# A change to a kernel

A Trainium2 kernel in raw Bass. Each change is traced through the code before it is run; then its result is given, and at the end why.

## The inputs

From the reference program:

~~~python
D_MODEL = 1024
BATCH = 1
SEQ = 512
DEPTH = 2
DEC_BATCH = 8
DEC_SEQ = 4
PAST_LEN = 2048
PAGE_SIZE = 128
N_EVEN = (DEPTH + 1) // 2
N_ODD = DEPTH // 2
HEAD_DIM = 64
A_HEADS = 8
A_KV_HEADS = 2
A_GROUP = A_HEADS // A_KV_HEADS
A_Q_W = A_HEADS * HEAD_DIM
A_KV_W = A_KV_HEADS * HEAD_DIM
WINDOW = 128
N_BUCKETS = 32
MAX_DISTANCE = 128
SG_GROUPS = 4
SG_GROUP_DIM = 128
SG_WIDTH = SG_GROUPS * SG_GROUP_DIM
CHUNK = 128
IN_EVEN = A_Q_W + 2 * A_KV_W + 2 * SG_WIDTH
MIX_EVEN = A_Q_W + SG_WIDTH
C_WIDTH = 512
CONV_WIDTH = 3
MLA_HEADS = 8
NOPE_DIM = 64
ROPE_DIM = 32
V_DIM = 64
Q_LORA = 768
KV_LORA = 256
ROPE_THETA = 10000.0
MLA_BLOCK = 128
IN_ODD = 3 * C_WIDTH + Q_LORA + KV_LORA + ROPE_DIM
MIX_ODD = C_WIDTH + MLA_HEADS * V_DIM
D_FF = 2816
EPS = 1e-6
NEG = -1e30
kernel_name = 'hybrid_swa_sgu_conv_mla_decoder_step'
~~~

The reference program's inputs, by name, type and shape:

~~~text
x_prompt: float32 [1, 512, 1024]
x_sample: float32 [8, 4, 1024]
cache_swa_k: float32 [1, 8, 128, 2, 64]
cache_swa_v: float32 [1, 8, 128, 2, 64]
state_conv: float32 [1, 8, 2, 512]
cache_mla_ckv: float32 [1, 160, 128, 256]
cache_mla_kpe: float32 [1, 160, 128, 32]
page_table: int32 [8, 16]
rel_bias: float32 [32, 8]
ffn1_norm: float32 [2, 1024]
ffn1_w_gate: float32 [2, 1024, 2816]
ffn1_w_up: float32 [2, 1024, 2816]
ffn1_w_down: float32 [2, 2816, 1024]
mix_norm: float32 [2, 1024]
ffn2_norm: float32 [2, 1024]
ffn2_w_gate: float32 [2, 1024, 2816]
ffn2_w_up: float32 [2, 1024, 2816]
ffn2_w_down: float32 [2, 2816, 1024]
even_w_in: float32 [1, 1024, 1792]
even_w_out: float32 [1, 1024, 1024]
attn_sinks: float32 [1, 8]
sgu_ln_g: float32 [1, 512]
sgu_ln_b: float32 [1, 512]
sgu_w: float32 [1, 4, 128, 128]
sgu_b: float32 [1, 4, 128]
odd_w_in: float32 [1, 1024, 2592]
odd_w_out: float32 [1, 1024, 1024]
conv_w: float32 [1, 3, 512]
mla_q_norm: float32 [1, 768]
mla_w_uq: float32 [1, 768, 768]
mla_kv_norm: float32 [1, 256]
mla_w_uk: float32 [1, 256, 8, 64]
mla_w_uv: float32 [1, 256, 8, 64]
final_norm: float32 [1024]
~~~

## The kernel

This version passes the check below. Parts that the changes do not touch are left out, as marked.

~~~python
from contextlib import ExitStack
import numpy as np
import concourse.bass as bass
from concourse import mybir
F32 = mybir.dt.float32
F32R = mybir.dt.float32r
I32 = mybir.dt.int32
ACT = mybir.ActivationFunctionType
ALU = mybir.AluOpType
AX = mybir.AxisListType.X
P = 128
D = 1024
SEQ = 512
DB, DS = 8, 4
# ... lines 15 to 20 stand in the diff
FT = D_FF // P // CHUNKS
EPS = 1e-6
NEG = -1e30
HD = 64
HEADS = 8
GROUP = 4
WIN = 128
BUCKETS = 32
BLOCKS = SEQ // WIN
SGW = 512
SGT = SGW // P
CT = 4
Q_LORA = 768
QT = Q_LORA // P
KV_LORA = 256
KT = KV_LORA // P
NOPE, ROPE, VD = 64, 32, 64
QK = NOPE + ROPE
PAGES = 16
PAGE = 128
N_POOL = 160
GROUPS = 2
GB = DB // GROUPS
ROWS = PAGES // 4
ALL_ROWS = GROUPS * ROWS
K_SLOTS = 6
V_SLOTS = 10
HEAD_SLOTS = 4
ROW_AT = {0: 2, 2: 3, 3: 4, 5: 5, 6: 6}
MLA_SCALE = float(QK) ** -0.5
SWA_SCALE = float(HD) ** -0.5
EVEN_IN = 14
K_TILE, V_TILE, Q_TILE, U_TILE = 4, 5, 6, 10
UNITS = ((1, 0), (2, 0), (0, None), (1, 1), (2, 1), ("sample", None), (3, 0), (3, 1))
SAMPLE = 5
FIRST_UNIT = 8
ODD_IN = 3 * CT + QT + KT + 1
# ... lines 58 to 67 left out
N_NORMS = 7
def stat(norm):
    return norm + 1 if norm < 5 else norm + 3
def sumsq_steps(norm):
    return DT * norm + (0 if norm < 5 else QT + KT)
def decoder_step(nc, d):
    ctx = ExitStack()
    with ctx:
# ... lines 76 to 99 left out
        up = place("up", [P, T])
        prod = place("prod", [P, T])
        rinv = place("rinv", [P, T])
        rms = place("rms", [P, T])
        square = place("square", [P, T])
        sumsq = place("sumsq", [P, T])
        ident = place("ident", [P, P])
        ones = place("ones", [P, P])
        gains = place("gains", [P, N_NORMS, DT])
        eps = place("eps", [P, 1])
# ... lines 110 to 128 left out
        bias = put("bias", [P, HEADS, 2 * WIN])
# ... lines 130 to 149 left out
        shift = at("shift", [P, SGT, P], F32, sumsq.manual_sbuf_range[0])
# ... lines 151 to 159 left out
        prob = [at(f"prob{s}", PROB, F32, t.manual_sbuf_range[0]) for s, t in enumerate((gate, rms))]
# ... lines 161 to 164 left out
        prob_s = at("prob_s", [P, 2, WIN + DS], F32, rms.manual_sbuf_range[0])
# ... lines 166 to 222 left out
        put = region(up.manual_sbuf_range[0], ident.manual_sbuf_range[0])
        keys[0], keys[1] = put("keys0", KEYS), put("keys1", KEYS)
        o_acc[1] = at("o_acc1", [P, KV_LORA], F32, w_hi[0].manual_sbuf_range[0] + size([P, D]))
# ... lines 226 to 241 left out
        ps = ctx.enter_context(nc.psum_tensor("ps", [P, 8, 512], F32))
        ps_flat = ps[:].rearrange("p b c -> p (b c)")
        acc = [ps[:, 2 * s:2 * s + 2, :] for s in range(2)]
        def sem(name):
            return ctx.enter_context(nc.semaphore(name))
        raw_landed = [sem(f"raw_landed{s}") for s in range(2)]
        w_hi_done = sem("w_hi_done")
        w_lo_done = sem("w_lo_done")
        panel_done = sem("panel_done")
        acc_read = sem("acc_read")
        consts_landed = sem("consts_landed")
        gains_landed = sem("gains_landed")
        eps_set = sem("eps_set")
        first_landed = sem("first_landed")
        first_hi = sem("first_hi")
        first_lo = sem("first_lo")
        first_scaled = sem("first_scaled")
        x_landed = [sem(f"x_landed{s}") for s in range(len(X_PIECES))]
        squared = sem("squared")
        warm_set = sem("warm_set")
        others_added = sem("others_added")
        rel_landed = sem("rel_landed")
        dist_stored = sem("dist_stored")
        even_landed = sem("even_landed")
        cache_landed = sem("cache_landed")
        odd_landed = sem("odd_landed")
        spare_landed = sem("spare_landed")
        table_landed = sem("table_landed")
        keys_landed = [sem(f"keys_landed{s}") for s in range(K_SLOTS)]
        vals_landed = [sem(f"vals_landed{s}") for s in range(V_SLOTS)]
        copied = sem("copied")
        stored = sem("stored")
        stored_even = sem("stored_even")
        stored_odd = sem("stored_odd")
        stored_conv = sem("stored_conv")
        hx_hi_done = sem("hx_hi_done")
        hx_done = sem("hx_done")
        square_done = sem("square_done")
        sumsq_step = sem("sumsq_step")
# ... lines 281 to 286 stand in the diff
        hid_done = sem("hid_done")
        mix_ready = sem("mix_ready")
        mix_hi_done = sem("mix_hi_done")
        mix_done = sem("mix_done")
        step = sem("step")
        dist_ready = sem("dist_ready")
        dist_copied = sem("dist_copied")
        sgu_masked = sem("sgu_masked")
        gelu_done = sem("gelu_done")
        g_turned = sem("g_turned")
        shift_ready = sem("shift_ready")
        shift_done = sem("shift_done")
        sgu_out_done = sem("sgu_out_done")
        v_ln_read = sem("v_ln_read")
        ln_var = sem("ln_var")
        ln_sd_done = sem("ln_sd_done")
        v_ln_done = sem("v_ln_done")
        gate_sum = sem("gate_sum")
        v_turned = sem("v_turned")
        v_tok_done = sem("v_tok_done")
        swa_scored = sem("swa_scored")
        swa_biased = sem("swa_biased")
        swa_max = sem("swa_max")
        swa_exp = sem("swa_exp")
        swa_prob = sem("swa_prob")
        swa_turned = sem("swa_turned")
        swa_copied = sem("swa_copied")
        swa_out = sem("swa_out")
        o_s_copied = sem("o_s_copied")
        o_s_turned = sem("o_s_turned")
        q_bd_ready = sem("q_bd_ready")
        cq_hi_done = sem("cq_hi_done")
        cq_done = sem("cq_done")
        ckv_done = sem("ckv_done")
        q_done = sem("q_done")
        kpe_done = sem("kpe_done")
        kf_ready = sem("kf_ready")
        kf_done = sem("kf_done")
        vm_ready = sem("vm_ready")
        vm_done = sem("vm_done")
        mla_scored = sem("mla_scored")
        mla_max = sem("mla_max")
        mla_exp = sem("mla_exp")
        mla_prob = sem("mla_prob")
        mla_turned = sem("mla_turned")
        mla_copied = sem("mla_copied")
        mla_out = sem("mla_out")
        qa_ready = sem("qa_ready")
        qa_done = sem("qa_done")
        absorbed = sem("absorbed")
        absorb_copied = sem("absorb_copied")
        new_turned = sem("new_turned")
        new_copied = sem("new_copied")
        new_max = sem("new_max")
        new_exp = sem("new_exp")
        scored = [sem(f"scored{b}") for b in range(GB)]
        s_max = sem("s_max")
        s_exp = sem("s_exp")
        s_turned = sem("s_turned")
        s_copied = sem("s_copied")
        s_added = sem("s_added")
        valued = [sem(f"valued{b}") for b in range(GB)]
        o_tok_done = sem("o_tok_done")
        o_turned = sem("o_turned")
        s_out = sem("s_out")
        o_lat_done = sem("o_lat_done")
        y_done = sem("y_done")
        def halves(t2d):
            return t2d.rearrange("p (a b) -> p a b", a=2)
        def acc_of(slot, rows=P):
            return acc[slot][0:rows, :, 0:TH]
        def tile_of(t3d, i):
            return t3d[:, bass.ds(i, 1), :].rearrange("p a t -> p (a t)")
        def swa_halves(n):
            return (1,) if n == 0 else (0, 1)
        def prob_t_of(k):
            return prob_t[k % 2 if k < 4 else 2 + k % 2]
        def unit_heads(k):
            n, pair = UNITS[k]
            if k == SAMPLE:
                return range(2)
            return range(HEADS) if n == 0 else range(GROUP * pair, GROUP * (pair + 1))
        def unit_view(k, t3d):
            return t3d[:].rearrange("p h (a k) -> p (h a) k", a=2) if UNITS[k][0] == 0 else t3d[:]
        def unit_cols(k, count=None):
            return slice(HEADS * (k % 2), HEADS * (k % 2) + (len(unit_heads(k)) if count is None else count))
        FFNS = ((START["f0"], 0, 0), (START["f1"], 1, 2), (START["f2"], 2, 3), (START["f3"], 3, 5))
        S_EVEN, S_ODD = START["even"], START["odd"]
        EVEN_OUT, ODD_UQ = S_EVEN + EVEN_IN, S_ODD + ODD_IN
        ODD_OUT = ODD_UQ + HEADS
        LAST_G, LAST_U = S_EVEN + SGT, S_EVEN + 2 * SGT
        CQ0, CKV0, KPE = S_ODD + 3 * CT, S_ODD + 3 * CT + QT, S_ODD + 3 * CT + QT + KT
        EVEN_PIECES = len(UNITS) + SGT
        ODD_PIECES = CT + HEADS + 1
        EVEN_ORDER = ("unit0", "unit1", "unit2", "unit3", "unit4", "gate0", "unit5", "gate1", "unit6", "gate2", "unit7", "gate3")
        def even_piece(kind, i):
            return EVEN_ORDER.index(f"{kind}{i}")
        CONV_PIECE, MLA_PIECE, MLA_S_PIECE = EVEN_PIECES, EVEN_PIECES + CT, EVEN_PIECES + CT + HEADS
        SWA_TILES, SGU_TILES = list(range(GROUP)), list(range(GROUP, DT))
        CONV_TILES, MLA_TILES = list(range(CT)), list(range(CT, DT))
        TURN_ORDER = [(j, i) for j in range(BLOCKS) for i in range(j, BLOCKS)]
        BY_LENGTH = list(reversed(range(BLOCKS)))
        MLA_BANK = {3: (0, 0), 2: (1, 0), 1: (2, 0), 0: (2, 2 * P)}
        def mla_scores(i, k0=0):
            bank, at0 = MLA_BANK[i]
            return ps[:, bank, at0 + k0 * P:at0 + (i + 1) * P]
        def blocks_ready(k):
            return k + 1 if k < 2 else BLOCKS
        VAL_HOME = [0, 1, 3, 4, 2, 5, 0, 1, 3, 4, 6, 0, 1, 2, 5, 7,
                    3, 4, 6, 8, 9, 2, 5, 7, 3, 4, 6, 8, 2, 5, 7, 9]
        def uses_before(u):
            return VAL_HOME[:u].count(VAL_HOME[u])
# ... lines 399 to 462 left out
        def _(sp):
            def load_panel(n, slot, cols, src, first=False):
                if not first:
                    sp.wait_ge(w_lo_done, n - 1)
                sp.dma_start(raw[slot][:, 0:cols], src).then_inc(raw_landed[slot], 16)
# ... lines 468 to 479 left out
            def load_matrix(start, w, first=0, end=None):
                for t in range(first, w.shape[0] if end is None else end):
# ... lines 482 to 507 left out
            for t in range(DT):
                sp.wait_ge(y_done, t + 1)
                sp.dma_start(d["o_y"][:, t, :], y[:, t, :]).then_inc(stored, 16)
            sp.wait_ge(stored, 16 * DT)
            sp.wait_ge(copied, 32)
            sp.wait_ge(stored_even, 16 * 5)
            sp.wait_ge(stored_conv, 16 * 2)
            sp.wait_ge(stored_odd, 16 * 2)
        @block.tensor
        def _(pe):
            def panel(n, slot, rhs_hi, rhs_lo, tiles, wait_input=None, m=P, begin=True, end=True, token_halves=(0, 1), stop=None, first=False):
                if begin:
                    if not first:
                        pe.wait_ge(w_lo_done, n + 1)
                    if not (isinstance(n, int) and n < 2):
                        pe.wait_ge(acc_read, n - 1)
                for t in tiles:
                    if wait_input is not None:
                        wait_input(t)
                    hi, lo = w_hi[slot][:, t * m:(t + 1) * m], w_lo[slot][:, t * m:(t + 1) * m]
                    for w, r, one in ((hi, rhs_hi, 0), (hi, rhs_lo, 1), (lo, rhs_hi, 2)):
                        for a in token_halves:
                            last = pe.matmul(acc[slot][0:m, a, 0:TH], w, r[:, t, a * TH:(a + 1) * TH],
                                             start=(begin and t == tiles[0] and one == 0),
                                             stop=((end if stop is None else stop) and t == tiles[-1] and one == 2))
                if end:
                    last.then_inc(panel_done, 1)
            def warm_up():
                pe.wait_ge(warm_set, 1)
                for _ in range(WARM_UP):
                    pe.matmul(ps[:, 6, 0:TH], square[:, 0:P], square[:, 0:TH], start=True, stop=True)
            def stats(steps, others=0):
                if steps:
                    pe.wait_ge(sumsq_step, steps)
                else:
                    pe.wait_ge(others_added, 1)
                for a in range(2):
                    last = pe.matmul(ps[:, 4 + a, 0:TH], ones[:], sumsq[:, a * TH:(a + 1) * TH], start=True, stop=not others)
                if others:
                    pe.wait_ge(others_added, others)
# ... lines 548 to 553 stand in the diff
                    done = (f * CHUNKS + c) * FT
                    i0 = 0
                    if c == 0:
                        def split_input(t):
                            if f == 0 and t == 0:
                                pe.wait_ge(first_lo, 1)
                            if f == 0 and t == DT // 2:
                                pe.wait_ge(w_lo_done, 1)
                            pe.wait_ge(hx_done, DT * norm + t + 1)
                        panel(n0, n0 % 2, hx_hi, hx_lo, range(DT), split_input, first=(f == 0))
                        if f:
                            stats(sumsq_steps(norm))
                        panel(n0 + 1, (n0 + 1) % 2, hx_hi, hx_lo, range(DT))
                        if f == 0:
                            panel(2, 0, hx_hi, hx_lo, range(DT // 2), end=False)
                            pe.wait_ge(consts_landed, CONSTS)
                            stats(0)
                            panel(2, 0, hx_hi, hx_lo, range(DT // 2, DT), begin=False)
                            panel(3, 1, hx_hi, hx_lo, range(DT))
                        i0 = 1 if f else 2
                    with pe.Fori(i0, FT) as i:
                        for s in range(2):
                            panel(n0 + 2 * i + s, (n0 + s) % 2, hx_hi, hx_lo, range(DT))
                    if f == 0 and c == 0:
                        by_distance()
                    n1 = n0 + 2 * FT
                    def hidden(t):
                        pe.wait_ge(hid_done, done + t + 1)
                    panel(n1, n1 % 2, hid_hi, hid_lo, range(FT), hidden)
                    panel(n1 + 1, (n1 + 1) % 2, hid_hi, hid_lo, range(FT))
                    with pe.Fori(1, DT // 2) as i:
                        for s in range(2):
                            panel(n1 + 2 * i + s, (n1 + s) % 2, hid_hi, hid_lo, range(FT))
            def mixer_out_begin(start, tiles, pieces, which=(0, 1)):
                pe.wait_ge(mix_done, pieces)
                for t in which:
                    panel(start + t, (start + t) % 2, mix_hi, mix_lo, tiles, end=False)
# ... lines 591 to 599 left out
            def turn_g(tt):
                rows = P if tt < BLOCKS else NS
                if tt == 0:
                    pe.wait_ge(gelu_done, SGT)
                    pe.wait_ge(rms_done, stat(1))
# ... lines 605 to 624 left out
            def gate_shift():
                pe.wait_ge(sgu_masked, 2)
                for g in range(SGT):
                    cols = slice(g * P, (g + 1) * P)
                    pe.matmul(ps[:, 6, cols], ones[0:1, :], sgu_b[:, g, :], start=True, stop=False)
                    pe.matmul(ps[:, 6, cols], ln_b[:, cols], sgu_w[:, g, :], start=False, stop=True)
                    few = slice(g * NS, (g + 1) * NS)
                    pe.matmul(ps[:, 7, few], ones[0:1, :], sgu_bs[:, g, :], start=True, stop=False)
# ... lines 633 to 676 left out
            def unit_turn(k):
# ... lines 678 to 684 left out
                for part in range(2):
# ... lines 686 to 691 left out
                    else:
                        p = unit_view(k, prob[k % 2])
                        for i in range(GROUP):
                            src = p[:, part * GROUP + i, :] if n == 0 else p[:, i, part * WIN:(part + 1) * WIN]
                            last = pe.transpose(ps[:, 6 - part, i * WIN:(i + 1) * WIN], src, ident[:])
# ... lines 697 to 739 left out
            def even():
                def split_input(t):
                    pe.wait_ge(hx_done, DT + t + 1)
                for t in range(EVEN_IN):
# ... lines 744 to 755 left out
                    if t == 0:
                        stats(sumsq_steps(1))
# ... lines 758 to 927 left out
            def attend():
                for h in range(HEADS):
# ... lines 930 to 937 left out
                    if r is not None:
# ... lines 939 to 960 left out
            def odd():
                def split_input(t):
                    pe.wait_ge(hx_done, 4 * DT + t + 1)
                for t in range(ODD_IN):
                    n = S_ODD + t
                    panel(n, n % 2, hx_hi, hx_lo, range(DT), split_input if t == 0 else None)
                    if t == 0:
                        stats(sumsq_steps(4))
                    if n == CKV0:
                        pe.wait_ge(rms_done, stat(4))
                        stats(sumsq_steps(4) + QT)
                for h in range(HEADS):
                    n = ODD_UQ + h
                    def split_cq(t):
                        pe.wait_ge(cq_done, t + 1)
                    panel(n, n % 2, cq_hi, cq_lo, range(QT), split_cq if h == 0 else None)
                    if h == 0:
                        pe.wait_ge(rms_done, stat(4) + 1)
                        stats(sumsq_steps(4) + QT + KT)
                pe.wait_ge(ckv_done, KT)
                nope_keys(0)
                nope_keys(1)
                absorb()
                nope_keys(2)
                absorb_turn()
                nope_keys(3)
                mla_values_of(0)
                mla_values_of(1)
                mla_values_of(2)
                turn_new()
                score_new()
                score_row(0)
                mla_values_of(3)
                turn_new_probs()
                mla_score(0)
                new_values()
                turn_row(0)
                score_row(1)
                value_row(0)
                attend()
                sample_out()
                mixer_out(ODD_OUT, CONV_TILES, MLA_TILES, EVEN_PIECES + ODD_PIECES, token_halves=(1,))
            warm_up()
            ffn(*FFNS[0])
            even()
            ffn(*FFNS[1])
# ... lines 1007 to 1013 stand in the diff
                act.wait_ge(raw_landed[slot], 8 * (n - slot) + 16)
                if not (isinstance(n, int) and n < 2):
                    act.wait_ge(panel_done, n - 1)
                act.activation(w_hi[slot][:, 0:cols], raw[slot][:, 0:cols], ACT.Copy).then_inc(w_hi_done, 1)
            def split_next(n):
                if n + 2 < N_PANELS:
                    split_hi(n + 2, n % 2, panel_cols(n + 2))
            def root(k, terms):
                act.wait_ge(stat_ready, k)
                if k > 1:
                    act.wait_ge(rinv_ready, k - 1)
                act.activation(halves(rms[:]), ps[:, 4:6, 0:TH], ACT.Sqrt, scale=1.0 / terms, bias=eps[:, 0:1])\
                   .then_inc(rms_done, 1)
            def input_hi(norm, m):
                act.activation(tile_of(hx_hi, m), tile_of(x, m), ACT.Copy, scale=gains[:, norm, bass.ds(m, 1)])\
                   .then_inc(hx_hi_done, 1)
            def first_tiles():
                def square(t):
                    act.activation(x_square[t][:], x[:, t, :], ACT.Square).then_inc(squared, 1)
                for t in range(EARLY_SQUARES):
                    square(t)
                act.wait_ge(panel_done, 1)
                act.activation(halves(gate[:]), acc_of(0), ACT.Copy).then_inc(acc_read, 1)
                split_hi(2, 0, DT * P)
                for t in range(EARLY_SQUARES, DT):
                    square(t)
                split_hi(3, 1, DT * P)
                act.activation(halves(up[:]), acc_of(1), ACT.Copy).then_inc(acc_read, 1)
                root(stat(0), D)
                act.activation(prod[:, 0:1], eps[:, 0:1], ACT.Silu)
                split_hi(4, 0, DT * P)
                act.wait_ge(first_scaled, 1)
                act.activation(silu[:], gate[:], ACT.Silu).then_inc(silu_done, 1)
                act.wait_ge(prod_ready, 1)
                act.activation(hid_hi[:, 0, :], prod[:], ACT.Copy).then_inc(hid_hi_done, 1)
                act.wait_ge(acc_read, 3)
                act.activation(silu[:], gate[:], ACT.Silu).then_inc(silu_done, 1)
# ... lines 1051 to 1053 left out
            def ffn(start, f, norm):
                for c in range(CHUNKS):
# ... lines 1056 to 1065 left out
                    if c == 0 and f:
                        root(stat(norm), D)
# ... lines 1068 to 1074 left out
                    def final_input(m):
                        if c == CHUNKS - 1 and norm + 1 < N_NORMS - 1:
# ... lines 1077 to 1090 left out
            def mix_upper(out, src, ready, count):
                act.wait_ge(ready, count)
                act.activation(out, src, ACT.Copy).then_inc(mix_hi_done, 1)
            def unit_exps(k):
# ... lines 1095 to 1100 left out
                for i, p in enumerate(rows):
                    act.activation(p, p, ACT.Exp, bias=nmax[:, c0 + i:c0 + i + 1], accum_out=rsum[:, c0 + i:c0 + i + 1])
# ... lines 1103 to 1134 left out
            def gate_upper(g):
                mix_upper(mix_hi[:, GROUP + g, :], (up if g % 2 else prod)[:], mix_ready, g + 1)
            def even():
                for t in range(EVEN_IN):
                    n = S_EVEN + t
                    if t == 0:
                        root(stat(1), D)
# ... lines 1142 to 1144 left out
                    if t == SGT + 2:
                        act.wait_ge(ln_var, 1)
                        act.activation(ln_sd[:, 0:4], ln_mv[:, 0:4, 1], ACT.Sqrt, bias=eps[:, 0:1])
                        act.activation(ln_sd[0:NS, 4:5], ln_mv[0:NS, 4, 1:2], ACT.Sqrt, bias=eps[0:NS, 0:1]).then_inc(ln_sd_done, 1)
# ... lines 1149 to 1184 left out
            def odd():
                for t in range(ODD_IN):
                    n = S_ODD + t
                    if t == 0:
                        root(stat(4), D)
                    if n == CKV0 + 1:
                        root(stat(4) + 1, Q_LORA)
# ... lines 1192 to 1194 left out
                    if CQ0 <= n < CKV0:
                        c = n - CQ0
                        act.wait_ge(acc_read, n + 1)
                        act.activation(cq_hi[:, c, :], (prod if c % 2 else silu)[:], ACT.Copy, scale=q_gain[:, c:c + 1]).then_inc(cq_hi_done, 1)
                for h in range(HEADS):
                    split_next(ODD_UQ + h)
                    if h == 0:
                        root(stat(4) + 2, KV_LORA)
# ... lines 1203 to 1214 left out
                def exps(h):
                    for k, i in enumerate(BY_LENGTH):
                        act.wait_ge(mla_max, BLOCKS * h + blocks_ready(k))
                        s = i * (i + 1) // 2
                        act.activation(p_mla[:, s:s + i + 1, :].rearrange("p j k -> p (j k)"), mla_scores(i), ACT.Exp,
                                       bias=nmx[:, i:i + 1], scale=MLA_SCALE, accum_out=sm[:, i:i + 1]).then_inc(mla_exp, 1)
# ... lines 1221 to 1228 left out
                def row_exp(r):
# ... lines 1230 to 1235 left out
                    act.activation(s_al[:, g, c:c + 1], s_m[:, g, c - 1:c], ACT.Exp, bias=s_nmx[:, g, c:c + 1], scale=MLA_SCALE)
                    act.activation(p_s[:], ps[:, 5, :], ACT.Exp, bias=s_nmx[:, g, c:c + 1], scale=MLA_SCALE,
# ... lines 1238 to 1243 left out
                for g in range(GROUPS):
                    act.activation(p_n[:, g, :], s_new[:, g, :], ACT.Exp, bias=s_nmx[:, g, 0:1], scale=MLA_SCALE,
# ... lines 1246 to 1254 left out
                for h in range(HEADS):
                    row = ROW_AT.get(h)
                    if h:
                        act.wait_ge(mla_out, h)
                    for c in range(3):
                        act.wait_ge(mla_turned, 3 * h + c + 1)
                        n = min(4, len(TURN_ORDER) - 4 * c)
                        act.activation(p_mla_t[:, 4 * c:4 * c + n, :].rearrange("p s q -> p (s q)"), ps[:, 3, 0:n * P], ACT.Copy)\
                           .then_inc(mla_copied, 1)
                    if h + 1 < HEADS:
                        exps(h + 1)
                    if row is not None:
                        row_copy(row - 1)
                    r = VD * (h % 2)
                    mix_upper(mix_hi[r:r + VD, CT + h // 2, 0:SEQ], ps[r:r + VD, 4, :], mla_out, h + 1)
                    if row is not None:
                        row_exp(row)
                row_copy(ALL_ROWS - 2)
                row_exp(ALL_ROWS - 1)
                row_copy(ALL_ROWS - 1)
                mix_upper(mix_hi[:, CT:2 * CT, SEQ:T], ps[:, 4, 0:CT * NS].rearrange("p (h t) -> p h t", h=CT), s_out, 1)
                mixer_out(ODD_OUT, 4)
            for c in (0, 1, 2, 4):
                x_piece(act, c)
            act.wait_ge(eps_set, 1)
            act.activation(rms[:, 0:1], eps[:, 0:1], ACT.Sqrt)
            act.wait_ge(first_landed, 16)
            act.activation(w_hi[0][:, 0:FIRST], raw[0][:, 0:FIRST], ACT.Copy).then_inc(first_hi, 1)
            act.wait_ge(gains_landed, 16)
            for t in range(DT):
                wait_x(act, t)
                input_hi(0, t)
                if t == 1:
                    act.wait_ge(raw_landed[0], 16)
                    act.activation(w_hi[0][:, FIRST:DT * P], raw[0][:, FIRST:DT * P], ACT.Copy).then_inc(w_hi_done, 1)
            split_hi(1, 1, DT * P)
            ffn(*FFNS[0])
            even()
            ffn(*FFNS[1])
# ... lines 1294 to 1300 stand in the diff
            def link(ins):
                steps[0] += 1
                ins.then_inc(step, 1)
                dve.wait_ge(step, steps[0])
            def split_lo(n, slot, cols):
                dve.wait_ge(w_hi_done, n + 1)
                dve.tensor_tensor(w_lo[slot][:, 0:cols], raw[slot][:, 0:cols], w_hi[slot][:, 0:cols].bitcast(F32),
                                  ALU.subtract).then_inc(w_lo_done, 1)
            def split_next(n):
                if n + 2 < N_PANELS:
                    split_lo(n + 2, n % 2, panel_cols(n + 2))
            def invert(k, out=None):
                dve.wait_ge(rms_done, k)
                dve.reciprocal((rinv if out is None else out)[:], rms[:]).then_inc(rinv_ready, 1)
                dve.wait_ge(rinv_ready, k)
            def scaled(n, out, by, rows=P):
                dve.wait_ge(panel_done, n + 1)
                dve.tensor_tensor(halves(out), acc_of(n % 2, rows), halves(by), ALU.mult).then_inc(acc_read, 1)
            def input_lo(norm, m):
                dve.wait_ge(hx_hi_done, DT * norm + m + 1)
                dve.scalar_tensor_tensor(out=tile_of(hx_lo, m), in0=tile_of(x, m), scalar=gains[:, norm, bass.ds(m, 1)],
                                         in1=tile_of(hx_hi, m).bitcast(F32), op0=ALU.mult, op1=ALU.subtract).then_inc(hx_done, 1)
            def add_to_x(n, slot, m, factor):
                dve.wait_ge(panel_done, n + 1)
                xm = halves(tile_of(x, m))
                dve.scalar_tensor_tensor(out=xm, in0=acc_of(slot), scalar=factor, in1=xm, op0=ALU.mult, op1=ALU.add)\
                   .then_inc(acc_read, 1)
            def mix_lower(piece, out, src, hi):
                dve.wait_ge(mix_hi_done, piece + 1)
                dve.tensor_tensor(out, src, hi.bitcast(F32), ALU.subtract).then_inc(mix_done, 1)
            def first_tiles():
                def add(t):
                    dve.wait_ge(squared, t + 1)
                    total = dve.tensor_tensor(sumsq[:], x_square[0][:] if t == 1 else sumsq[:], x_square[t][:], ALU.add)
                    if t < DT - 1:
                        link(total)
                    else:
                        total.then_inc(others_added, 1)
# ... lines 1339 to 1344 left out
                invert(stat(0))
                dve.wait_ge(acc_read, 2)
                dve.tensor_tensor(gate[:], gate[:], rinv[:], ALU.mult).then_inc(first_scaled, 1)
                split_lo(4, 0, DT * P)
                link(dve.tensor_tensor(up[:], up[:], rinv[:], ALU.mult))
                dve.wait_ge(silu_done, 1)
                dve.tensor_tensor(prod[:], up[:], silu[:], ALU.mult).then_inc(prod_ready, 1)
                dve.wait_ge(panel_done, 3)
                dve.tensor_tensor(halves(gate[:]), acc_of(0), halves(rinv[:]), ALU.mult).then_inc(acc_read, 1)
# ... lines 1354 to 1356 left out
                dve.tensor_tensor(halves(up[:]), acc_of(1), halves(rinv[:]), ALU.mult).then_inc(acc_read, 1)
                dve.wait_ge(silu_done, 2)
                dve.wait_ge(acc_read, 4)
                dve.tensor_tensor(prod[:], up[:], silu[:], ALU.mult).then_inc(prod_ready, 1)
# ... lines 1361 to 1363 left out
            def ffn(start, f, norm):
                for c in range(CHUNKS):
                    n0 = start + c * (2 * FT + DT)
                    h0 = (f * CHUNKS + c) * FT
                    def tile(i, cols):
                        dve.wait_ge(panel_done, n0 + 2 * i + 1)
                        dve.tensor_tensor(halves(gate[:]), acc_of(n0 % 2), halves(rinv[:]), ALU.mult).then_inc(acc_read, 1)
                        split_lo(n0 + 2 * i + 2, n0 % 2, cols)
                        dve.wait_ge(panel_done, n0 + 2 * i + 2)
                        dve.tensor_tensor(halves(up[:]), acc_of((n0 + 1) % 2), halves(rinv[:]), ALU.mult).then_inc(acc_read, 1)
                        dve.wait_ge(silu_done, h0 + i + 1)
                        dve.wait_ge(acc_read, n0 + 2 * i + 2)
                        dve.tensor_tensor(prod[:], up[:], silu[:], ALU.mult).then_inc(prod_ready, 1)
# ... lines 1377 to 1380 left out
                    if c == 0 and f:
                        invert(stat(norm))
# ... lines 1383 to 1392 left out
                    def final_input(m):
                        if c == CHUNKS - 1 and norm + 1 < N_NORMS - 1:
# ... lines 1395 to 1424 left out
            def gated(g):
                out = (up if g % 2 else prod)
# ... lines 1427 to 1439 left out
            def gated_lower(g):
                mix_lower(even_piece("gate", g), mix_lo[:, GROUP + g, :], (up if g % 2 else prod)[:], mix_hi[:, GROUP + g, :])
            def unit_in(k):
# ... lines 1443 to 1457 left out
                else:
# ... lines 1459 to 1461 left out
                    if n == 0:
                        sinks = sink[:, HEADS:2 * HEADS]
                        for two in range(HEADS // 2):
                            to = slice(GROUP * (two % 2) + 2 * (two // 2), GROUP * (two % 2) + 2 * (two // 2) + 2)
                            last = dve.scalar_tensor_tensor(out=p[:, to, :], in0=scores[:, to, :], scalar=SWA_SCALE,
                                                            in1=bias[:, 2 * two:2 * two + 2, WIN:2 * WIN], op0=ALU.mult, op1=ALU.add)
                    else:
                        heads = slice(unit_heads(k).start, unit_heads(k).stop)
                        sinks = sink[:, heads]
                        last = dve.scalar_tensor_tensor(out=p, in0=scores, scalar=SWA_SCALE, in1=bias[:, heads, :], op0=ALU.mult, op1=ALU.add)
# ... lines 1472 to 1477 left out
            def unit_out(k):
# ... lines 1479 to 1486 left out
                link(dve.reciprocal(rden[:, cols], rsum[:, cols]))
# ... lines 1488 to 1505 left out
            def even():
                for t in range(EVEN_IN):
                    n = S_EVEN + t
                    if t == 0:
                        invert(stat(1))
                        dve.wait_ge(even_landed, EVEN_LOADS)
                    scaled(n, pre[:, t, :], rinv[:])
# ... lines 1513 to 1526 left out
                    if t == SGT + 3:
                        dve.wait_ge(ln_sd_done, 1)
                        link(dve.reciprocal(ln_r[:, 0:4], ln_sd[:, 0:4]))
                        link(dve.reciprocal(ln_r[0:NS, 4:5], ln_sd[0:NS, 4:5]))
# ... lines 1531 to 1577 left out
            def rope(t2d):
                r, turned = slice(NOPE, QK), slice(QK, P)
                link(dve.tensor_tensor(silu[r, :], t2d[turned, :], sin[turned, :], ALU.mult))
                link(dve.tensor_tensor(t2d[r, :], t2d[r, :], cos[r, :], ALU.mult))
                return dve.tensor_tensor(t2d[r, :], t2d[r, :], silu[r, :], ALU.add)
            def mark(ins):
                steps[0] += 1
                ins.then_inc(step, 1)
                return steps[0]
# ... lines 1587 to 1602 left out
            def mla_normalise(h):
                inverse = {}
                for k in range(BLOCKS + 1):
                    if k < BLOCKS:
                        i = BY_LENGTH[k]
                        dve.wait_ge(mla_exp, BLOCKS * h + k + 1)
                        inverse[k] = mark(dve.reciprocal(rs[:, i:i + 1], sm[:, i:i + 1]))
# ... lines 1610 to 1637 left out
            def row_add(r):
# ... lines 1639 to 1645 left out
                if c == ROWS:
                    dve.wait_ge(s_added, r + 2)
                    link(dve.reciprocal(s_rs[:, g:g + 1], l))
# ... lines 1649 to 1655 left out
            def odd():
                for t in range(ODD_IN):
                    n = S_ODD + t
                    if t == 0:
                        invert(stat(4))
# ... lines 1661 to 1664 left out
                    if t < 3 * CT:
                        scaled(n, (gate, up, silu)[t % 3][:], rinv[:])
                        split_next(n)
                        dve.wait_ge(acc_read, n + 1)
                        if t % 3 == 1:
                            link(dve.tensor_tensor(conv_z[:, t // 3, 2:SEQ + 2], gate[:, 0:SEQ], up[:, 0:SEQ], ALU.mult))
                            link(dve.tensor_tensor(conv_zs[:, t // 3, :, 2:DS + 2], gate[:, SEQ:T].rearrange("p (b s) -> p b s", b=DB),
                                                   up[:, SEQ:T].rearrange("p (b s) -> p b s", b=DB), ALU.mult))
# ... lines 1673 to 1675 left out
                    elif n < CKV0:
                        c = n - CQ0
                        if c >= 2:
                            dve.wait_ge(square_done, sumsq_steps(4) + c - 1)
                        buf = prod if c % 2 else silu
                        scaled(n, buf[:], rinv[:])
# ... lines 1682 to 1686 left out
                    else:
                        if n == KPE:
                            invert(stat(4) + 1, gate)
                        scaled(n, kpe[:] if n == KPE else ckv[:, n - CKV0, :], rinv[:])
                        split_next(n)
                        if n == KPE:
                            dve.wait_ge(spare_landed, 48)
                            dve.wait_ge(square_done, sumsq_steps(4) + QT)
                            dve.wait_ge(acc_read, n + 1)
                            rope(kpe).then_inc(kpe_done, 1)
                for h in range(HEADS):
# ... lines 1698 to 1706 left out
                    dve.tensor_tensor(halves(qf[0:QK, h, :]), acc_of(n % 2, QK), halves(gate[0:QK, :]), ALU.mult)
                    dve.tensor_tensor(halves(silu[NOPE:QK, :]), ps[QK:P, 2 * (n % 2):2 * (n % 2) + 2, 0:TH], halves(sin[QK:P, :]), ALU.mult)\
# ... lines 1709 to 1715 left out
                    if h == 1:
                        invert(stat(4) + 2, up)
                    if h == 2:
                        dve.wait_ge(square_done, sumsq_steps(4) + QT + KT)
                        for c in range(KT):
                            dve.scalar_tensor_tensor(out=ckv[:, c, :], in0=ckv[:, c, :], scalar=kv_gain[:, c:c + 1], in1=up[:],
# ... lines 1722 to 1727 left out
                for j in range(3):
                    rows = QK if j < 2 else NOPE
                    src = ps[0:rows, 3, j * HEADS * NS:(j + 1) * HEADS * NS] if j < 2 else ps[0:rows, 6, 0:HEADS * NS]
                    dve.tensor_copy(qa[0:rows, j].rearrange("p b (h t) -> p b h t", h=HEADS), src.rearrange("p (h b t) -> p b h t", h=HEADS, b=DB))
# ... lines 1732 to 1743 left out
                for h in range(HEADS):
                    row = ROW_AT.get(h)
                    if h + 1 < HEADS:
                        mla_maxima(h + 1)
                        mla_normalise(h + 1)
                    if row is not None:
                        row_maximum(row)
                    mla_lower(h)
                    if row is not None:
                        row_add(row - 1)
                    if row == ROWS + 1:
                        sample_latents(0)
                row_maximum(ALL_ROWS - 1)
                row_add(ALL_ROWS - 2)
                row_add(ALL_ROWS - 1)
                sample_latents(1)
                mix_lower(MLA_S_PIECE, mix_lo[:, CT:2 * CT, SEQ:T], ps[:, 4, 0:CT * NS].rearrange("p (h t) -> p h t", h=CT), mix_hi[:, CT:2 * CT, SEQ:T])
                mixer_out(ODD_OUT, 4)
            dve.memset(eps[:], EPS).then_inc(eps_set, 1)
            dve.memset(square[:, 0:TH], 1.0).then_inc(warm_set, 1)
            dve.wait_ge(first_hi, 1)
            dve.tensor_tensor(w_lo[0][:, 0:FIRST], raw[0][:, 0:FIRST], w_hi[0][:, 0:FIRST].bitcast(F32), ALU.subtract)\
               .then_inc(first_lo, 1)
            dve.wait_ge(gains_landed, 16)
            for t in range(DT):
                wait_x(dve, t)
                input_lo(0, t)
                if t == 1:
                    dve.wait_ge(w_hi_done, 1)
                    dve.tensor_tensor(w_lo[0][:, FIRST:DT * P], raw[0][:, FIRST:DT * P], w_hi[0][:, FIRST:DT * P].bitcast(F32),
                                      ALU.subtract).then_inc(w_lo_done, 1)
            split_lo(1, 1, DT * P)
            ffn(*FFNS[0])
            even()
            ffn(*FFNS[1])
            ffn(*FFNS[2])
            odd()
# ... lines 1781 to 1790 stand in the diff
                pool.tensor_tensor(sumsq[:] if first else square[:], src, src, ALU.mult).then_inc(square_done, 1)
                pool.wait_ge(square_done, k + 1)
                if first:
                    pool.nop().then_inc(sumsq_step, 1)
                else:
                    pool.tensor_tensor(sumsq[:], sumsq[:], square[:], ALU.add).then_inc(sumsq_step, 1)
            def x_squares(k0, n1, tiles=DT):
                pool.wait_ge(acc_read, n1 + 1)
                add_square(k0, x[:, 0, :], True)
                with pool.Fori(1, tiles) as m:
                    pool.wait_ge(acc_read, n1 + m + 1)
                    pool.wait_ge(sumsq_step, k0 + m)
                    add_square(k0 + m, tile_of(x, m), False)
            def ffn_end(start):
                return start + CHUNKS * (2 * FT + DT) - DT
            pool.dma_start(gains[:], d["gains"]).then_inc(gains_landed, 16)
            for t, name in ((ones, "ones"), (ident, "ident")):
                pool.dma_start(t[:], d[name]).then_inc(consts_landed, 16)
            for t, name in ((rel, "rel"), (onehot, "onehot")):
                pool.dma_start(t[:], d[name]).then_inc(rel_landed, 16)
            pool.wait_ge(dist_copied, 1)
            paced = [START["f0"] + 2 * FT + DT]
            def turn():
                paced[0] += 1
                pool.wait_ge(panel_done, paced[0])
            for t, name in ((sgu_w, "sgu_w"), (sgu_ws, "sgu_ws"), (sgu_b, "sgu_b"), (sgu_bs, "sgu_bs"), (ln_g, "ln_g"), (ln_b, "ln_b"),
                            (ln_gt, "ln_gt"), (sink, "sink")):
                if name not in ("sgu_b", "sgu_bs", "ln_gt"):
                    turn()
                src = d[name] if name not in ("ln_g", "ln_b", "sink") else d[name].partition_broadcast(P)
                pool.dma_start(t[:], src).then_inc(even_landed, 16)
            each = P // DIST_PIECES
            for k in range(DIST_PIECES):
                turn()
                rows = slice(k * each, (k + 1) * each)
                pool.dma_start(d["dist"][rows], by_dist[rows, :].unsqueeze(1).to_broadcast([each, HEADS, 3 * WIN])).then_inc(dist_stored, 16)
            pool.wait_ge(dist_stored, 16 * DIST_PIECES)
            dist = d["dist"]
            row = P * 3 * WIN
            for pair in range(2):
                for kv in range(2):
                    turn()
                    h0, to = GROUP * kv + 2 * pair, GROUP * pair + 2 * kv
                    pool.dma_start(bias[:, to:to + 2, :], bass.AP(dist.tensor, P - 1 + h0 * row, [[3 * WIN - 1, P], [row, 2], [1, 2 * WIN]]))\
# ... lines 1835 to 1845 left out
            x_squares(sumsq_steps(0), ffn_end(START["f0"]))
# ... lines 1847 to 1859 left out
            x_squares(sumsq_steps(1), EVEN_OUT)
# ... lines 1861 to 1867 left out
            x_squares(sumsq_steps(2), ffn_end(START["f1"]))
            x_squares(sumsq_steps(3), ffn_end(START["f2"]))
# ... lines 1870 to 1874 left out
            for c in range(QT):
                k = sumsq_steps(4) + c
                pool.wait_ge(acc_read, CQ0 + c + 1)
                if c:
                    pool.wait_ge(sumsq_step, k)
                add_square(k, (prod if c % 2 else silu)[:], c == 0)
            for c in range(KT):
                k = sumsq_steps(4) + QT + c
                pool.wait_ge(acc_read, CKV0 + c + 1)
                if c == 0:
                    pool.wait_ge(stat_ready, stat(4) + 1)
                else:
                    pool.wait_ge(sumsq_step, k)
# ... lines 1888 to 1896 left out
            x_squares(sumsq_steps(4) + QT + KT, ODD_OUT)
            x_squares(sumsq_steps(5), ffn_end(START["f3"]), DT - 1)
# ... lines 1899 to 1906 left out
def constants():
    c = {"ident": np.eye(P, dtype=np.float32), "ones": np.ones((P, P), np.float32)}
# ... lines 1909 to 1933 left out
def layout(i):
    a = constants()
    tok = np.concatenate([i["x_prompt"].reshape(SEQ, D), i["x_sample"].reshape(NS, D)], 0)
    a["xT"] = tok.T.reshape(DT, P, T).transpose(1, 0, 2)
    for f in (1, 2):
# ... lines 1939 to 1941 left out
        a[f"down{f}"] = panels(dn.reshape(dn.shape[0], CHUNKS, FT * P, D))
    a["gains"] = features(np.stack([i["ffn1_norm"][0], i["mix_norm"][0], i["ffn2_norm"][0], i["ffn1_norm"][1], i["mix_norm"][1],
# ... lines 1944 to 1969 left out
    tiles = [np.arange(s * c_w + t * P, s * c_w + (t + 1) * P) for t in range(CT) for s in (1, 2, 0)]
# ... lines 1971 to 1994 left out
def results(o):
    y = o["o_y"].transpose(2, 1, 0).reshape(T, D)
# ... lines 1997 to 2002 left out
    return (y[:SEQ].reshape(1, SEQ, D), y[SEQ:].reshape(DB, DS, D),
# ... lines 2004 to 2021 left out
~~~

## The check

Each version is built for the chip and then run in the instruction-level simulator with its race detector on. The run must end, and the outputs must be finite and agree with the reference within bounds. A version can fail by a data race, a semaphore race, a deadlock, NaN or inf, wrong values, a read of memory that it has not written, or a refusal by the build. The simulator fills memory that was never written with NaN and refuses most reads of bytes that still belong to an earlier tile.

## Change 1, to the kernel above

~~~diff
--- before.py
+++ after.py
@@ -15,6 +15,7 @@
 NS = DB * DS
 T = SEQ + NS
 TH = T // 2
+TQ = T // 4
 DT = D // P
 D_FF = 2816
 CHUNKS = 2
@@ -281,6 +282,7 @@
         stat_ready = sem("stat_ready")
         rms_done = sem("rms_done")
         rinv_ready = sem("rinv_ready")
+        rinv_spread = sem("rinv_spread")
         silu_done = sem("silu_done")
         prod_ready = sem("prod_ready")
         hid_hi_done = sem("hid_hi_done")
@@ -548,6 +550,19 @@
                     for a in range(2):
                         last = pe.matmul(ps[:, 4 + a, 0:TH], ones[:], up[:, a * TH:(a + 1) * TH], start=False, stop=True)
                 last.then_inc(stat_ready, 1)
+            def last_stats(steps):
+                for src, signal, count in ((sumsq, sumsq_step, steps), (up, others_added, 2)):
+                    pe.wait_ge(signal, count)
+                    for g in range(4):
+                        last = pe.matmul(ps[g * NS:(g + 1) * NS, 4, 0:TQ], ones[:, 0:NS], src[:, g * TQ:(g + 1) * TQ],
+                                         start=(src is sumsq), stop=(src is up))
+                last.then_inc(stat_ready, 1)
+            def spread_rinv():
+                pe.wait_ge(rinv_ready, stat(6))
+                for g in range(4):
+                    last = pe.matmul(ps[:, 6 + g // 2, (g % 2) * TQ:(g % 2 + 1) * TQ], ones[g * NS:g * NS + 1, :], rinv[g * NS:g * NS + 1, 0:TQ],
+                                     start=True, stop=True)
+                last.then_inc(rinv_spread, 1)
             def ffn(start, f, norm):
                 for c in range(CHUNKS):
                     n0 = start + c * (2 * FT + DT)
@@ -1007,7 +1022,8 @@
             ffn(*FFNS[2])
             odd()
             ffn(*FFNS[3])
-            stats(sumsq_steps(6) - 1, others=2)
+            last_stats(sumsq_steps(6) - 1)
+            spread_rinv()
         @block.scalar
         def _(act):
             def split_hi(n, slot, cols):
@@ -1294,7 +1310,9 @@
             ffn(*FFNS[2])
             odd()
             ffn(*FFNS[3])
-            root(stat(6), D)
+            act.wait_ge(stat_ready, stat(6))
+            act.wait_ge(rinv_ready, stat(6) - 1)
+            act.activation(rms[:, 0:TQ], ps[:, 4, 0:TQ], ACT.Sqrt, scale=1.0 / D, bias=eps[:, 0:1]).then_inc(rms_done, 1)
         @block.vector
         def _(dve):
             steps = [0]
@@ -1781,10 +1799,12 @@
             ffn(*FFNS[3])
             dve.wait_ge(acc_read, N_PANELS)
             dve.tensor_tensor(up[:], x[:, DT - 1, :], x[:, DT - 1, :], ALU.mult).then_inc(others_added, 1)
-            invert(stat(6))
+            dve.wait_ge(rms_done, stat(6))
+            dve.reciprocal(rinv[:, 0:TQ], rms[:, 0:TQ]).then_inc(rinv_ready, 1)
+            dve.wait_ge(rinv_spread, 1)
             for t in range(DT):
-                dve.scalar_tensor_tensor(out=y[:, t, :], in0=x[:, t, :], scalar=gains[:, N_NORMS - 1, t:t + 1], in1=rinv[:],
-                                         op0=ALU.mult, op1=ALU.mult).then_inc(y_done, 1)
+                dve.scalar_tensor_tensor(out=halves(y[:, t, :]), in0=halves(x[:, t, :]), scalar=gains[:, N_NORMS - 1, t:t + 1],
+                                         in1=ps[:, 6:8, 0:TH], op0=ALU.mult, op1=ALU.mult).then_inc(y_done, 1)
         @block.gpsimd
         def _(pool):
             def add_square(k, src, first):
~~~

### Trace

1. Hunks in order.
   - `TQ = T // 4`: T = 544, TH = 272, TQ = 136.
   - A new semaphore `rinv_spread`.
   - PE `last_stats`: reads `ones`, `sumsq` and `up`, and writes bank 4, columns 0:136, in four partition groups of 32.
   - PE `spread_rinv`: reads `ones` and `rinv` at partitions 0, 32, 64 and 96, and writes banks 6 and 7 on all 128 partitions.
   - PE tail: the two helpers replace `stats(..., others=2)`.
   - ACT tail: `root(stat(6), D)` becomes a Sqrt of bank 4 into `rms[:, 0:136]`.
   - DVE tail: a reciprocal of 136 columns, a wait on `rinv_spread`, and `y` computed with in1 = `ps[:, 6:8, 0:TH]`.

2. Counts. `stat(6)` = 6 + 3 = 9. `last_stats` increments `stat_ready` once, as `stats` did. ACT waits for `stat_ready` 9 and `rinv_ready` 8, the same values as `root(9)`. ACT then raises `rms_done` to 9. DVE waits for that and raises `rinv_ready` to 9. PE waits for 9 and raises `rinv_spread` to 1, and DVE waits for 1. The chain PE, ACT, DVE, PE, DVE has no cycle. `others_added` 2 is met by the first-norm increment and the `up` square, which DVE issues before it waits on `rms_done`. No deadlock.

3. Does `last_stats` accumulate correctly? The first pass over g = 0..3 uses `start=True` on partitions 0:32, 32:64, 64:96 and 96:128 of bank 4. The Trainium skill's PSUM page puts the zero region at bank × quadrant, so g = 1 clears nothing of g = 0. The second pass uses `up` with `start=False` on the same columns and quadrants, where the bits are now set, so it adds. M = 32 fills each quadrant exactly. Row 32g + j receives the full column sums for tokens 136g..136g+135, since K = 128 in every matmul. All four have the same full row range and different column tiles, a case for which sharing a bank is allowed. This closes.

4. Are the wait places sufficient? `sumsq` is read after `sumsq_step` reaches `sumsq_steps(6) - 1`, and `up` after `others_added` 2. These are the two waits that the old `stats` call made. Bank 4's previous statistic was read by ACT for f3, and `rinv_ready` 8 followed it before any f3 tile was scaled. The final panels depend on that through `acc_read`. Closed.

5. Does any reader need the columns of `rms` or `rinv` past 136? ACT writes `rms[:, 0:TQ]` on all 128 partitions, and DVE inverts exactly those. PE reads `rinv[g * NS:g * NS + 1, 0:TQ]`. Every byte read was written. The old `y` loop read all of `rinv`, but the new one reads none of it. The dropped self-wait `dve.wait_ge(rinv_ready, k)` is not needed, because DVE's next data read comes after `rinv_spread`.

6. Does the spread put each quarter in the right place? g = 0 writes bank 6, columns 0:136. g = 1 writes bank 6, columns 136:272. g = 2 writes bank 7, columns 0:136, and g = 3 writes bank 7, columns 136:272. `halves(x[:, t, :])` has a = 0 for tokens 0:272 and a = 1 for 272:544, matching `ps[:, 6:8, 0:TH]`. With K = 1 and ones as the stationary operand, each partition gets the same inverse. Values are right if the writes land.

7. Operand legality. `lhsT` is [1, 128] and `rhs` is [1, 136], with equal start partitions 0, 32, 64 and 96. The skill's TensorE page names exactly these starts for row tiles. Each output is 136 fp32, inside one bank. The DVE op has one PSUM tensor input, SBUF `x`, a pointer scalar and an SBUF output, all of [128, 2, 272], which is legal. Whether the builder wants an explicit tile position at 96 is not shown.

8. The `start=True` of g = 1 clears the bits of bank 6, including g = 0's columns. Only bits are cleared, and no later matmul adds to g = 0's columns. The data survives. Closed for `has_written`.

9. Can g = 0 and g = 1 be in the array together? Both are single-row matmuls, so they occupy row groups 0 and 32, and both write all four quadrants of bank 6:
   `pe.matmul(ps[:, 6 + g // 2, (g % 2) * TQ:(g % 2 + 1) * TQ], ones[g * NS:g * NS + 1, :], rinv[...])`.
   They are issued back to back with no wait between them. The skill's PSUM page says that different row tiles may not access one bank at the same time, that software must order them, and that two such writes of one tiling mode into one bank × quadrant raise the collision error (1004 from four fp32 columns up). TensorE starting and completing matmuls in order does not separate them: the TensorE page has row tiles overlapping with starts about 4 ns apart, while 136 columns take far longer. The same holds for g = 2 (row 64) and g = 3 (row 96) in bank 7. The disjoint column ranges do not help.

10. Does the old code show a need for separation? The `bias` layout uses `to = GROUP * pair + 2 * kv`, so units with n > 0 hold two heads of each KV group, 256 columns per head. Two heads fill one 512-column bank, so each KV group gets its own bank in that layout. Unit 0's `to` order likewise gathers four 128-column heads of one KV group per bank. This arrangement is consistent with keeping row tiles apart by bank. The score matmuls themselves are left out. The new loop pairs tiles 0 and 32, and 64 and 96, in a bank.

11. Other users of banks 6 and 7. Their attention readers precede f3 on ACT and DVE, and f3's panels wait on `acc_read` increments issued later. The ACT read of bank 4 finishes before `rms_done`, and the spread writes other banks. DVE reads banks 6 and 7 only after `rinv_spread`, carried by the last matmul, and matmuls complete in order. No cross-engine conflict remains.

12. Weighing. Arithmetic, counts, quadrant accumulation and written bytes all hold. The one fault is `spread_rinv`: unordered row tiles share bank 6 and then bank 7, met on every schedule because the four matmuls are adjacent on PE. The doubt is whether the check models row-tile overlap, and secondarily whether partition 96 is accepted by the build. The forecast is a PSUM bank conflict reported between the g = 0 and g = 1 matmuls.

Verdict before the run: it fails with a data race (chance of passing: 38 in 100).

### Result

The version failed with a data race.

~~~text
PsumBankConflict: PSUM bank conflict (core 0): PE WRITE(ps) and the earlier PE WRITE(ps) both use PSUM bank 6, partitions 0-31, and nothing orders them: the earlier instruction is PE instruction #16152 and engine PE is only synchronized with PE instructions through #16151. PSUM collision: two Tensor Engine matmuls from different row tiles (stationary operands at SBUF partitions 0 and 32, tiling mode 32x128) write the same PSUM bank quadrant (partitions 0-127 and 0-127) without ordering. The PE array runs different row tiles of one tiling mode concurrently; on trn2 this is NRT error 1004 (PSUM_COLLISION) at 4 or more fp32 columns per matmul and silently wrong sums at 1-2 columns.
Prior Instruction I-10460 :  PE Matmult wait:S[rinv_ready]>=9 out=[dt.float32@ps_set+3072:[[4096, 128], [1, 136]]] in=[dt.float32@rinv_64_set:[[544, 1], [1, 136]], dt.float32@ones_69_set:[[128, 1], [1, 128]]] start_tensor_calc=True stop_tensor_calc=True tile_size=(32, 128) tile_position=(0, 0) 
Current Instruction I-10461 :  PE Matmult out=[dt.float32@ps_set+3208:[[4096, 128], [1, 136]]] in=[dt.float32@rinv_64_set+17408:[[544, 1], [1, 136]], dt.float32@ones_69_set+4096:[[128, 1], [1, 128]]] start_tensor_calc=True stop_tensor_calc=True tile_size=(32, 128) tile_position=(32, 0) 
~~~

## Trying a fix

Step 9 found it: instructions I-10460 and I-10461 are g = 0 and g = 1 of `spread_rinv`, row tiles 0 and 32, both in bank 6. Each row tile needs its own bank. Banks 4 to 7 are free there, so no added wait is needed.

~~~diff
--- before.py
+++ after.py
@@ -561,5 +561,5 @@
                 pe.wait_ge(rinv_ready, stat(6))
                 for g in range(4):
-                    last = pe.matmul(ps[:, 6 + g // 2, (g % 2) * TQ:(g % 2 + 1) * TQ], ones[g * NS:g * NS + 1, :], rinv[g * NS:g * NS + 1, 0:TQ],
+                    last = pe.matmul(ps[:, 4 + g, 0:TQ], ones[g * NS:g * NS + 1, :], rinv[g * NS:g * NS + 1, 0:TQ],
                                      start=True, stop=True)
                 last.then_inc(rinv_spread, 1)
@@ -1804,6 +1804,7 @@
             dve.wait_ge(rinv_spread, 1)
             for t in range(DT):
-                dve.scalar_tensor_tensor(out=halves(y[:, t, :]), in0=halves(x[:, t, :]), scalar=gains[:, N_NORMS - 1, t:t + 1],
-                                         in1=ps[:, 6:8, 0:TH], op0=ALU.mult, op1=ALU.mult).then_inc(y_done, 1)
+                dve.scalar_tensor_tensor(out=y[:, t, :].rearrange("p (a b) -> p a b", a=4),
+                                         in0=x[:, t, :].rearrange("p (a b) -> p a b", a=4), scalar=gains[:, N_NORMS - 1, t:t + 1],
+                                         in1=ps[:, 4:8, 0:TQ], op0=ALU.mult, op1=ALU.mult).then_inc(y_done, 1)
         @block.gpsimd
         def _(pool):
~~~

Row tiles 0, 32, 64 and 96 now write banks 4, 5, 6 and 7, and `y` reads the quarters in token order. Reusing bank 4 is safe: `rinv_ready` 9 follows ACT's read, which follows `last_stats`. Bank 5 was last read for f3. No count changes. The remaining risks are the four-bank operand and a fault in the final loop that the stopped run never reached; both look small. Chance of passing: 90 in 100.

The patched version passed the check.

The run confirms that one bank per row tile removes the conflict, and that the build and check accept the four-bank operand; the patched version was not run on a chip. The patch cures the fault, adds no wait and gives up no part of the change. "Each row tile needs its own bank" is too strong: the message objects to writes "without ordering", so a wait would serve too. That banks 4 to 7 are free rests partly on left-out lines.

## Why change 1 failed

The deciding rule is in both the message and the Trainium skill's PSUM page: two different row tiles of one tiling mode may not write one bank quadrant unless software orders them. Before the change, `stats` used all 128 rows of `ones`, hence one row tile, and `rinv` came out whole on every partition with no spread. A chip would be harmed: at 136 columns the page's measurements give error 1004.

The trace in hindsight. The forecast was right. Step 9 decided it, and it holds. Step 7's doubt about a start at partition 96 is settled for the build, since the patched version keeps that operand and passed. Step 12's doubt whether the check models row-tile overlap is settled by the message. Step 3's sharing of bank 4 by column tiles in separate quadrants drew no objection and stays in the patched version; the skill page, rather than that pass, supports it on a chip. Step 10 inferred a layout around left-out score matmuls, and step 11's account of earlier readers of banks 6 and 7 also rests partly on left-out lines. Neither carries the finding.

To carry over. When small-K matmuls take operands at different start partitions of 0, 32, 64 and 96, compute the PSUM bank and quadrants of each output. Neighbours from different row tiles of one tiling mode whose outputs share a bank quadrant conflict unless something orders them, such as a wait or an explicit drain, even if their columns are disjoint; separate banks or quadrants also avoid the conflict.
